# A change to a kernel

A Trainium2 kernel in raw Bass. Each change is traced through the code before it is run; then its result is given, and at the end why.

## The inputs

From the reference program:

~~~python
D_MODEL = 1024
BATCH = 1
SEQ = 512
DEPTH = 1
N_HEADS = 8
HEAD_DIM = 64
ATTN_WIDTH = N_HEADS * HEAD_DIM
IDX_HEADS = 4
IDX_DIM = 64
TOPK_MAX = 256
Q_BLOCK = 128
POOL_WINDOWS = (2, 4, 8, 16)
POOL_GROUPS = 4
POOL_GROUP_DIM = 128
POOL_WIDTH = POOL_GROUPS * POOL_GROUP_DIM
D_FF = 2816
CONV_WIDTH = 3
EPS = 1e-6
N_MOD = 6
IN_SIZES = (ATTN_WIDTH, ATTN_WIDTH, ATTN_WIDTH,
            IDX_HEADS * IDX_DIM, IDX_DIM, IDX_HEADS,
            POOL_WIDTH,
            D_MODEL, D_MODEL)
IN_TOTAL = sum(IN_SIZES)
kernel_name = "hybrid_dsa_pool_convffn_block"
_drawn_inputs = setup_inputs
def setup_inputs(seed: int = 0) -> dict:
    key = jax.random.key(seed)
    ks = jax.random.split(key, 20)
    f = jnp.float32
    D = D_MODEL
    nrm = lambda k, shape, fan: jax.random.normal(k, shape, f) * (fan ** -0.5)
    return {
        "x": jax.random.normal(ks[0], (BATCH, SEQ, D), f),
        "c": jax.random.normal(ks[1], (BATCH, D), f),
        "w_ada": nrm(ks[2], (DEPTH, D, N_MOD * D), D) * 0.5,
        "b_ada": jax.random.normal(ks[3], (DEPTH, N_MOD * D), f) * 0.02,
        "norm1_g": 1.0 + 0.05 * jax.random.normal(ks[4], (DEPTH, D), f),
        "w_in": nrm(ks[5], (DEPTH, D, IN_TOTAL), D),
        "q_norm_g": 1.0 + 0.05 * jax.random.normal(ks[6], (DEPTH, HEAD_DIM), f),
        "k_norm_g": 1.0 + 0.05 * jax.random.normal(ks[7], (DEPTH, HEAD_DIM), f),
        "w_attn_br": nrm(ks[8], (DEPTH, ATTN_WIDTH, D), ATTN_WIDTH),
        "w_pool_grp": nrm(ks[9], (DEPTH, POOL_GROUPS, POOL_GROUP_DIM, POOL_GROUP_DIM), POOL_GROUP_DIM),
        "pool_scale": 1.0 + 0.1 * jax.random.normal(ks[10], (DEPTH, POOL_WIDTH), f),
        "w_pool_br": nrm(ks[11], (DEPTH, POOL_WIDTH, D), POOL_WIDTH),
        "w_out": nrm(ks[12], (DEPTH, D, D), D),
        "norm2_g": 1.0 + 0.05 * jax.random.normal(ks[13], (DEPTH, D), f),
        "w_up": nrm(ks[14], (DEPTH, D, 2 * D_FF), D),
        "conv_w": nrm(ks[15], (DEPTH, CONV_WIDTH, 2 * D_FF), CONV_WIDTH),
        "conv_b": jax.random.normal(ks[16], (DEPTH, 2 * D_FF), f) * 0.02,
        "w_down": nrm(ks[17], (DEPTH, D_FF, D), D_FF),
    }
def setup_inputs(seed=0):
    import zlib
    import numpy as np
    out = dict(_drawn_inputs(seed))
    spreads = {}
    factors = {'norm1_g': 3.005,
     'q_norm_g': 8.0,
     'k_norm_g': 8.0,
     'pool_scale': 3.569,
     'norm2_g': 3.736,
     'conv_b': 8.0}
    for name, (base, spread) in spreads.items():
        noise = np.random.default_rng([zlib.crc32(name.encode()), seed]).standard_normal(out[name].shape)
        drawn = base * np.exp(spread * noise) if base else spread * noise
        out[name] = __import__('jax').numpy.asarray(drawn.astype(out[name].dtype))
    for name, factor in factors.items():
        out[name] = (out[name] * factor).astype(out[name].dtype)
    return out
~~~

## The kernel

This version passes the check below. Parts that the changes do not touch are left out, as marked.

~~~python
from contextlib import ExitStack
import concourse.bass as bass
from concourse import mybir
F32 = mybir.dt.float32
F32R = mybir.dt.float32r
ALU = mybir.AluOpType
ACT = mybir.ActivationFunctionType
AX_X = mybir.AxisListType.X
P = 128
S, D, FF = 512, 1024, 2816
H, HD = 8, 64
IH = 4
TOPK = 128
TAPS = 3
EPS = 1e-6
NT = S // P
KD = D // P
KA = H * HD // P
KF = FF // P
# ... lines 20 to 22 left out
C_Q, C_K, C_V, C_QI, C_KI = 0, 512, 1024, 1536, 1792
C_U = C_KI + HD + IH
# ... lines 25 to 37 left out
NPAIRS = offset(NT)
STEPS = NT * H
SLOTS = STEPS + 5
ORDER = (0, 3, 1, 2)
FILLERS = tuple((kind, m + n) for kind, m in (("gp", 2), ("pb", 0), ("gp", 4), ("pb", 2), ("gp", 6), ("pb", 4),
                                              ("pb", 6), ("ga", 0), ("ga", 2)) for n in range(2))
MC, WC = 480, NT * 2 * H
ROW_LOADS = 11
ROW_TURN = {1: 0, 3: 1, 4: 2, 2: 3, 5: 4}
THREE = ((0, 0), (0, 1), (1, 0))
HALVES = (slice(0, S // 2), slice(S // 2, S))
def index_steps(n):
    return range(IH * (n - 1), IH * n) if n else ()
def step_of(t):
    pair, r = divmod(t, 2 * NT)
    return 2 * pair + r % 2, ORDER[r // 2]
def finished(t):
    pair, e = divmod(t - 2 * NT - 3, 2 * NT)
    return (pair, e) if pair >= 0 and e < 2 else None
# ... lines 57 to 63 stand in the diff
}
class Schedule:
    def __init__(self):
        self.items = []
        self.last_use = []
        self.open = {}
        self.units = []
        self.item_of = []
        self.unit = {}
        self.chunk = {}
        self.bank = []
        self.ring = -1
        self.home = []
        self.ringed = 0
        self.before = []
        self.drains = []
    def stage(self, w, columns, k0, k1, chunks):
        self.items.append(("w", w, columns, k0, k1, chunks))
        self.last_use.append(None)
# ... lines 83 to 108 left out
        self.before.append(max((k for k in range(n) if self.bank[k] == at), default=None))
# ... lines 110 to 125 left out
def schedule():
    s = Schedule()
    for kind, n in (("qi", 2), ("kw", 1), ("q", KA), ("u", KA), ("v", KA)):
# ... lines 129 to 158 left out
def build_layer(nc, x, c, w_ada, b_ada, norm1_g, w_in, q_norm_g, k_norm_g, w_attn_br, w_pool_grp, pool_scale,
# ... lines 160 to 175 left out
    with ExitStack() as ctx:
# ... lines 177 to 194 left out
        qgain = place("qgain", [P, 1], F32)
# ... lines 196 to 200 left out
        alibi = place("alibi", [P, NT * H], F32)
        wi = place("wi", [P, NT * IH], F32)
        top8 = place("top8", [P, NT, 8], F32)
        smax = place("smax", [P, STEPS], F32)
        sbias = place("sbias", [P, STEPS], F32)
        ssum = place("ssum", [P, STEPS], F32)
        sinv = place("sinv", [P, STEPS], F32)
        hT_at = at[0]
        hT = place("hT", [P, 2, KD, S], F32R)
        K1 = 1024
        base = at[0]
        assert base + 107 * K1 + 32 <= nc.sbuf_usable_end, (base, nc.sbuf_usable_end)
        def arena(name, shape, dt, kb):
            return place(name, shape, dt, base + int(kb * K1))
        xT = arena("xT", [P, KD, S], F32, 0)
        rows = arena("rows", [P, 3, P], F32, 20)
        crow = arena("crow", [KD, P], F32, 22)
        mrow = arena("mrow", [1, D], F32, 32)
        junk = arena("junk", [P, 2, D], F32, 24)
# ... lines 220 to 234 stand in the diff
        dsel = arena("dsel", [P, NPAIRS], F32, 88)
        iscore = arena("iscore", [P, NPAIRS - P], F32, 93)
        work = arena("work", [P, NPAIRS - P], F32, 97.5)
        relu = arena("relu", [P, 2, S], F32, 102)
        kroot = arena("kroot", [P, KA, S], F32, 16)
        u = [arena(f"u{n}", [P, PAD + S], F32, 64 + 2.0625 * n) for n in range(2)]
        wsum = [arena(f"wsum{n}", [P, PAD + S], F32, 68.125 + 2.0625 * n) for n in range(2)]
        pmean = [arena(f"pmean{n}", [P, S], F32, 72.25 + 2 * n) for n in range(2)]
        pooled = [arena(f"pooled{n}", [P, 2, S], F32R, (103, 80)[n]) for n in range(2)]
        mix = arena("mix", [P, 2, KA, S], F32R, 48)
        ypool = arena("ypool", [P, KD, S], F32, 64)
        pT = arena("pT", [P, 2, 2, S], F32R, 80)
        logit = arena("logit", [P, 2, S], F32, 93)
        prob = arena("prob", [P, 3, S], F32, 97)
        macc = arena("macc", [P, D], F32, 103)
        nrm = arena("nrm", [P, 2, S], F32, 97)
        diag = arena("diag", [P, NT, P], F32, 101)
        eps = arena("eps", [P, 1], F32, 107)
        gate_row = arena("gate_row", [P, D], F32, 97)
# ... lines 254 to 270 left out
        banks = [ctx.enter_context(nc.psum_tensor(f"bank{n}", [P, S], F32)) for n in range(8)]
        SC, PT, OB = banks[3:5], banks[5:7], banks[7]
        HEADS = (OB, banks[2])
        TURN = ((SC[1], PT[0]), (PT[1], OB))
# ... lines 275 to 278 left out
        def sem(name):
            return ctx.enter_context(nc.semaphore(name))
# ... lines 281 to 296 left out
        drained = {"act": sem("drained_act"), "dve": sem("drained_dve")}
        act_step = sem("act_step")
        dve_step = sem("dve_step")
# ... lines 300 to 306 left out
        mean_ok = sem("mean_ok")
        root_ok = sem("root_ok")
        diag_ok = sem("diag_ok")
        root_b = sem("root_b")
        mod_sum = sem("mod_sum")
        mod_first = sem("mod_first")
        mod_row = sem("mod_row")
        mod_turn = sem("mod_turn")
        mod_col = sem("mod_col")
        mod_ok = sem("mod_ok")
        n_ok = sem("n_ok")
        h_hi = sem("h_hi")
        h_lo = sem("h_lo")
        sq_ok = sem("sq_ok")
        sq_used = sem("sq_used")
        qk_mean = sem("qk_mean")
        qk_root = sem("qk_root")
        qk_inv = sem("qk_inv")
# ... lines 325 to 332 stand in the diff
        wi_ok = sem("wi_ok")
        i_dot = sem("i_dot")
        i_relu = sem("i_relu")
        i_sum = sem("i_sum")
        sel_ok = sem("sel_ok")
        v_t = sem("v_t")
        v_hi = sem("v_hi")
        v_lo = sem("v_lo")
        w_step = sem("w_step")
        w_ok = sem("w_ok")
        pad_ok = sem("pad_ok")
        p_ok = sem("p_ok")
        p_hi = sem("p_hi")
        p_lo = sem("p_lo")
        linear = sem("linear")
        score = sem("score")
        logit_ok = sem("logit_ok")
        bias_ok = sem("bias_ok")
# ... lines 351 to 385 left out
            def did(self, ins, signal=None):
                signal = self.step if signal is None else signal
                self.n[id(signal)] = self.n.get(id(signal), 0) + 1
                ins.then_inc(signal, 1)
                self.last = (signal, self.n[id(signal)])
                return self.last
# ... lines 392 to 394 left out
        def bank(name):
            return banks[sch.bank[sch.chunk[name]]]
        def await_chunk(eng, name):
            eng.wait_ge(used, sch.unit[name] + 1)
        def await_drained(eng, name):
            who, n = drained_count[sch.chunk[name]]
            eng.wait_ge(drained[who], n)
        def await_bank(eng, name):
            before = sch.before[sch.chunk[name]]
            if before is not None:
                who, n = drained_count[before]
                eng.wait_ge(drained[who], n)
# ... lines 407 to 434 left out
        def _(sp):
# ... lines 436 to 469 left out
            for r, src in ((V_Q, q_norm_g), (V_K, k_norm_g)):
                for half in range(2):
                    sp.dma_start(rows[r:r + 1, 0, half * HD:(half + 1) * HD], src).then_inc(rows_in, 16)
# ... lines 473 to 509 left out
        def _(pool):
# ... lines 511 to 524 left out
            pool.affine_select(out=halves[:, 0:1], in_=halves[:, 0:1], compare_op=ALU.is_gt, fill=0.0, base=HD,
                               pattern=[[0, 1]], channel_multiplier=-1).then_inc(consts, 1)
            pool.affine_select(out=halves[:, 1:2], in_=halves[:, 1:2], compare_op=ALU.is_ge, fill=0.0, base=-HD,
# ... lines 528 to 531 left out
            def low_parts(upto):
                while summed[0] < upto:
# ... lines 534 to 537 left out
                    pool.tensor_tensor(unit_split(n, 1), unit_source(n), unit_split(n, 0).bitcast(F32),
                                       ALU.subtract).then_inc(low, 1)
                    summed[0] += 1
            adds = [0]
            def window_sums(g):
                pool.wait_ge(drained["act"], drained_count[sch.chunk["u", g]][1])
                if g:
                    pool.wait_ge(p_ok, g)
                if g < 2:
                    pool.memset(u[g][:, 0:PAD], 0.0).then_inc(pad_ok, 1)
                    pool.wait_ge(pad_ok, g + 1)
                src, have = u[g % 2], 1
                while have < WINDOWS[g]:
                    if have > 1:
                        pool.wait_ge(w_step, adds[0])
                    dst = wsum[0] if src is not wsum[0] else wsum[1]
                    last = 2 * have == WINDOWS[g]
                    ins = pool.tensor_tensor(dst[:, 2 * have - 1:], src[:, 2 * have - 1:],
                                             src[:, have - 1:PAD + S - have], ALU.add)
                    if last:
                        ins.then_inc(w_ok, 1)
                    else:
                        ins.then_inc(w_step, 1)
                        adds[0] += 1
                    src, have = dst, 2 * have
            def pooled_low(g):
# ... lines 564 to 573 stand in the diff
            window_sums(0)
            through(("v", 0))
            window_sums(1)
            pooled_low(0)
            through(("v", 1))
            window_sums(2)
            through(("v", 2))
            pooled_low(1)
            window_sums(3)
            through(("mg", 1))
            through(("k", 2))
            pooled_low(2)
# ... lines 586 to 596 stand in the diff
            me = Progress(act, act_step)
            made = [0]
            def high_parts(upto):
                while made[0] < min(upto, len(sch.units)):
                    n = made[0]
                    if sch.item_of[n] is None:
                        act.wait_ge(wgrp_in, 16)
                    else:
                        await_item(act, sch.item_of[n])
                    if unit_before(n) is not None:
                        act.wait_ge(used, unit_before(n) + 1)
                        act.wait_ge(low, unit_before(n) + 1)
                    me.did(act.activation(unit_split(n, 0), unit_source(n), ACT.Copy), high)
                    made[0] += 1
            def chunk(name):
                await_chunk(act, name)
                high_parts(sch.unit[name] + 1 + NRING)
            act.wait_ge(c_t, 1)
            me.did(act.activation(csil[:, :], banks[2][:, 0:KD], ACT.Silu), c_silu)
            act.wait_ge(x_in, 16 * NT)
            for t in range(NT):
                if t >= 2:
                    act.wait_ge(x_sum, t - 1)
                me.did(act.activation(junk[:, t % 2, :], xtok[:, t, :], ACT.Square,
                                      accum_out=tstat[:, 0, t:t + 1]), x_sum)
            for k in range(KD):
                if k % 2 == 0:
                    act.wait_ge(x_t, k + 1)
                    me.did(act.activation(xT[:, k, :], (SC + PT)[k % 4][:, :], ACT.Copy), x_kept[0])
            act.wait_ge(mean_ok, 1)
            me.did(act.activation(tstat[:, 2, :], tstat[:, 1, :], ACT.Sqrt), root_ok)
            for half in range(2):
                act.wait_ge(mod_first, 1)
                me.did(act.activation(mrow[:, half * S:(half + 1) * S], banks[half][0:1, :], ACT.Copy), mod_row)
            high_parts(NRING)
            act.wait_ge(mod_ok, 2)
            for k in range(KD):
                act.wait_ge(n_ok, k + 1)
# ... lines 635 to 646 stand in the diff
                if n >= 2:
                    act.wait_ge(i_sum, n - 1)
                me.did(act.activation(relu[:, n % 2, 0:(i + 1) * P], SC[n % 2][:, 0:(i + 1) * P], ACT.Relu,
                                      scale=HD ** -0.5), i_relu)
            def squared(n, name):
                if n >= 2:
                    act.wait_ge(sq_used, n - 1)
                me.did(act.activation(sq[:, n % 2, :], bank(name)[:, :], ACT.Square), sq_ok)
            for m in range(KA):
                for k in index_steps(m)[:3]:
# ... lines 657 to 663 stand in the diff
                act.wait_ge(v_t, m + 1)
                me.did(act.activation(vS[:, :, 0, 2 * m:2 * m + 2, :],
                                      PT[m % 2][:, :].rearrange("p (t h d) -> p t h d", t=NT, h=2), ACT.Copy), v_hi)
            def v_raw(m):
                chunk(("v", m))
                if m >= 2:
                    act.wait_ge(v_t, m - 1)
                me.did(act.activation(vraw[:, m % 2, :], bank(("v", m))[:, :], ACT.Copy), drained["act"])
            def mixed(g):
                name = ("mg", g)
                chunk(name)
                me.did(act.activation(mix[:, 0, g, :], bank(name)[:, :], ACT.Copy,
                                      scale=vec[:, V_POOL + g:V_POOL + g + 1]), part_hi)
            def k_spread(m):
                src = stat[:, 2, :].rearrange("p (t h) -> p t h", h=2 * H)[:, :, H + 2 * m:H + 2 * m + 2]
                if m == 0:
# ... lines 680 to 688 stand in the diff
                    act.wait_ge(p_ok, g - 1)
                me.did(act.activation(u[g % 2][:, PAD:PAD + S], bank(("u", g))[:, :], ACT.Copy), drained["act"])
            def pooled_high(g):
                act.wait_ge(p_ok, g + 1)
                if g >= 2:
                    act.wait_ge(used, sch.unit["mg", g - 2] + 1)
                me.did(act.activation(pooled[g % 2][:, 0, :], pmean[g % 2][:, :], ACT.Copy), p_hi)
            def k_raw(m):
                chunk(("k", m))
                squared(KA + m, ("k", m))
                me.did(act.activation(kraw[:, m, :], bank(("k", m))[:, :], ACT.Copy), drained["act"])
            def pool_gate(m):
                chunk(("gp", m))
                me.did(act.activation(ypool[:, m, :], bank(("gp", m))[:, :], ACT.Tanh, scale=0.5), drained["act"])
            u_raw(0)
            u_raw(1)
            pooled_high(0)
            u_raw(2)
            u_raw(3)
            pooled_high(1)
            v_raw(0)
            v_raw(1)
            v_high(0)
            v_raw(2)
            v_high(1)
            v_raw(3)
            v_high(2)
            k_raw(0)
            v_high(3)
            mixed(0)
            pooled_high(2)
            k_raw(1)
            mixed(1)
            pooled_high(3)
            k_raw(2)
            mixed(2)
            k_raw(3)
            act.wait_ge(qk_mean, 1)
            me.did(act.activation(stat[:, 1, :], stat[:, 0, :], ACT.Sqrt), qk_root)
# ... lines 728 to 748 stand in the diff
                if n == 0:
                    act.wait_ge(used, sch.unit["pb", KD - 1] + 1)
                if n >= 4:
                    act.wait_ge(m_ok, n - 3)
                me.did(act.activation(tga[:, n % 4, :], bank(("ga", n))[:, :], ACT.Tanh, scale=0.5), drained["act"])
            for t in range(SLOTS):
                if finished(t) is not None:
                    m, e = finished(t)
                    act.wait_ge(pv_ok, t - 4)
                    me.did(act.activation(qT[e * HD:(e + 1) * HD, 0, m, :], HEADS[e][0:HD, :], ACT.Copy), head_hi)
                if t < STEPS:
                    if t + 1 < STEPS:
                        alibi_terms(t + 1)
                    h, i = step_of(t)
                    n = (i + 1) * P
                    act.wait_ge(bias_ok, t + 1)
                    if t >= 3:
                        act.wait_ge(prob_t, t - 2)
                    r = i * 2 * H + h
                    me.did(act.activation(prob[:, t % 3, 0:n], logit[:, t % 2, 0:n], ACT.Exp,
                                          bias=sbias[:, t:t + 1], scale=stat[:, 2, r:r + 1],
                                          accum_out=ssum[:, t:t + 1]), exp_ok)
                if 3 <= t < STEPS + 3:
# ... lines 772 to 775 left out
                    me.did(act.activation(pT[:, (t - 3) % 2, 0, 0:n], PT[(t - 3) % 2][:, 0:n], ACT.Copy), pt_hi)
# ... lines 777 to 793 left out
            def merged_high(m):
                act.wait_ge(m_ok, m + 1)
                me.did(act.activation(merged[:, 0, m, :], msum[:, m % 2, :], ACT.Copy, scale=0.5), m_hi)
# ... lines 797 to 815 left out
            def token_root(t):
                act.wait_ge(x2_sum, t + 1)
                me.did(act.activation(tstat[:, 2, t:t + 1], tstat[:, 1, t:t + 1], ACT.Sqrt, bias=eps[:, 0:1],
                                      scale=1.0 / D), x2_root)
            def scaled(t):
# ... lines 821 to 823 left out
                for half in range(2):
                    cols = slice(half * S, (half + 1) * S)
                    me.did(act.activation(xs[:, t % 2, cols], xtok[:, t, cols], ACT.Copy, scale=tstat[:, 3, t:t + 1]),
                           xs_ok)
            def h2_high(t, half):
                ks = slice(half * KD // 2, (half + 1) * KD // 2)
                act.wait_ge(full_ok, 2 * t + half + 1)
                me.did(act.activation(hT[:, 0, ks, t * P:(t + 1) * P], full[:, t % 2, ks, :], ACT.Copy), h2_hi)
# ... lines 832 to 852 left out
            def last_tap(kind, m, y):
                col = m if kind == "ua" else KF + m
                chunk((kind, m))
                me.did(act.activation(y[:, m % 2, :], bank((kind, m))[:, :], ACT.Identity,
                                      bias=conv[:, TAPS * 2 * KF + col:TAPS * 2 * KF + col + 1],
                                      scale=conv[:, (TAPS - 1) * 2 * KF + col:(TAPS - 1) * 2 * KF + col + 1]), y_tap)
            def gu_high(m):
                act.wait_ge(g_ok, m + 1)
                me.did(act.activation(guT[:, 0, m, :], ya[:, m % 2, :], ACT.Copy), gu_hi)
# ... lines 862 to 875 left out
        def _(dve):
# ... lines 877 to 879 left out
            def vectors():
# ... lines 881 to 885 left out
                me.did(dve.tensor_scalar(qgain[:, :], vec[:, V_Q:V_Q + 1], HD ** -0.5, None, ALU.mult), vecs)
                dve.wait_ge(consts, 12)
                me.did(dve.reciprocal(invn[:, :], invn[:, :]))
            def mod_row_of(j, k):
# ... lines 890 to 909 left out
                if k == 0:
                    if j == 2:
                        dve.wait_ge(used, sch.unit["mg", KA - 2] + 1)
                    if j == 5:
                        dve.wait_ge(gate_sum, 2)
                    me.did(dve.tensor_scalar(acc[:, :], row, csil[:, 0:1], None, ALU.mult), mod_sum)
                else:
                    dve.wait_ge(mod_sum, KD * ROW_TURN[j] + k)
                    me.did(dve.scalar_tensor_tensor(out=acc[:, :], in0=row, scalar=csil[:, k:k + 1],
                                                    in1=acc[:, :], op0=ALU.mult, op1=ALU.add), mod_sum)
# ... lines 920 to 922 left out
            def mod_vector(j):
# ... lines 924 to 931 left out
                if j in (1, 4):
                    me.settle()
                    gain = vec[:, V_NORM1:V_NORM1 + KD] if j == 1 else vec[:, V_NORM2:V_NORM2 + KD]
                    me.did(dve.scalar_tensor_tensor(out=gs[:, j // 4, :], in0=mod[:, j * KD:(j + 1) * KD], scalar=1.0,
                                                    in1=gain, op0=ALU.add, op1=ALU.mult), gain_ok)
            def gate_vector(n):
                dve.wait_ge(gate_in, 16 * (n + 1))
                dve.wait_ge(gate_sum, 2 * (n + 1))
                for half in range(2):
                    cols = slice(half * S, (half + 1) * S)
                    me.did(dve.tensor_tensor(gate_row[:, cols], gate_banks(n)[half][:, :], gate_row[:, cols],
                                             ALU.add), gate_ok)
            def roots():
                me.did(dve.tensor_scalar(tstat[:, 1, :], tstat[:, 0, :], 1.0 / D, EPS, ALU.mult, ALU.add), mean_ok)
# ... lines 946 to 948 left out
                for t in range(NT):
                    last = me.did(dve.tensor_scalar(diag[:, t, :], ident[:, :], tstat[:, 3, t:t + 1], None, ALU.mult),
                                  diag_ok)
            def norm():
                dve.wait_ge(root_b, 1)
                me.settle()
                def low_part(k):
                    dve.wait_ge(h_hi, k + 1)
                    me.did(dve.scalar_tensor_tensor(
                        out=hT[:, 1, k, :], in0=nrm[:, k % 2, :], scalar=mod[:, k:k + 1],
                        in1=hT[:, 0, k, :].bitcast(F32), op0=ALU.add, op1=ALU.subtract), h_lo)
                for k in range(KD):
                    if k >= 2:
                        dve.wait_ge(h_lo, k - 1)
                    me.did(dve.scalar_tensor_tensor(out=nrm[:, k % 2, :], in0=xT[:, k, :], scalar=gs[:, 0, k:k + 1],
                                                    in1=SC[0][:, :], op0=ALU.mult, op1=ALU.mult), n_ok)
                    if k:
                        low_part(k - 1)
                low_part(KD - 1)
            dve.wait_ge(c_silu, 1)
            for k in range(1, KD, 2):
                dve.wait_ge(x_t, k + 1)
                me.did(copy_of(xT[:, k, :], (SC + PT)[k % 4][:, :]), x_kept[1])
                if k == 3:
                    mod_rows(1, 0)
            dve.wait_ge(x_sum, NT)
            roots()
            vectors()
            for q in range(1, KD // 2):
                mod_rows(1, q)
            mod_vector(1)
            mod_vector(0)
            dve.wait_ge(x_kept[0], KD // 2)
            norm()
            mod_rows(3, 0)
# ... lines 984 to 998 stand in the diff
                return tensor[:, offset(i) - P:offset(i + 1) - P]
            def index_sum(n):
                i, h = n // IH + 1, n % IH
                acc = row_of(iscore, i)
                dve.wait_ge(i_relu, n + 1)
                me.settle()
                w = wi[:, i * IH + h:i * IH + h + 1]
                r = relu[:, n % 2, 0:(i + 1) * P]
                if h == 0:
                    me.did(dve.tensor_scalar(acc, r, w, None, ALU.mult), i_sum)
                else:
                    me.did(dve.scalar_tensor_tensor(out=acc, in0=r, scalar=w, in1=acc, op0=ALU.mult, op1=ALU.add),
                           i_sum)
                if h == IH - 1:
                    me.settle()
                    me.did(dve.tensor_tensor(acc[:, i * P:], acc[:, i * P:], cap[:, :], ALU.min))
            rounds = [0]
            def top_rounds(n):
                for _ in range(n):
                    src = work if rounds[0] else iscore
                    me.settle()
                    found = [me.did(dve.max(top8[:, i, :], row_of(src, i))) for i in range(1, NT)]
                    for i in range(1, NT):
                        me.settle(found[i - 1])
                        me.did(dve.match_replace(out=row_of(work, i), in_to_replace=top8[:, i, :],
                                                 in_values=row_of(src, i), imm_value=TAKEN))
                    rounds[0] += 1
# ... lines 1026 to 1035 stand in the diff
            def v_low(m):
                dve.wait_ge(v_hi, m + 1)
# ... lines 1038 to 1044 stand in the diff
                                                op0=ALU.mult, op1=ALU.subtract), drained["dve"])
            def pool_mean(g):
                window = WINDOWS[g]
                src, own, mean = wsum[g % 2], u[g % 2], pmean[g % 2]
                dve.wait_ge(w_ok, g + 1)
                if g >= 2:
                    dve.wait_ge(p_lo, g - 1)
                me.did(dve.scalar_tensor_tensor(out=mean[:, window - 1:], in0=src[:, PAD + window - 1:],
                                                scalar=1.0 / window, in1=own[:, PAD + window - 1:],
                                                op0=ALU.mult, op1=ALU.subtract))
                me.did(dve.tensor_tensor(mean[:, 0:window - 1], src[:, PAD:PAD + window - 1], invn[:, 0:window - 1],
                                         ALU.mult))
                me.settle()
                me.did(dve.tensor_tensor(mean[:, 0:window - 1], mean[:, 0:window - 1], own[:, PAD:PAD + window - 1],
                                         ALU.subtract), p_ok)
            def k_normed(m):
                dve.wait_ge(kroot_t, m + 1)
                me.did(dve.scalar_tensor_tensor(out=kraw[:, m, :], in0=kraw[:, m, :], scalar=vec[:, V_K:V_K + 1],
                                                in1=(SC + PT)[m][:, :], op0=ALU.mult, op1=ALU.mult), kn_ok)
# ... lines 1064 to 1082 left out
            for i in range(1, NT):
                me.did(dve.tensor_scalar(dsel[:, offset(i):offset(i + 1)], row_of(work, i), TAKEN_BELOW, BIG,
                                         ALU.is_gt, ALU.mult))
# ... lines 1086 to 1090 left out
            dve.wait_ge(sq_used, 2 * KA)
            me.did(dve.tensor_scalar(stat[:, 0, :], OB[:, 0:NT * 2 * H], 1.0 / HD, EPS, ALU.mult, ALU.add), qk_mean)
            dve.wait_ge(qk_root, 1)
            me.did(dve.reciprocal(stat[:, 2, :], stat[:, 1, :]), qk_inv)
            for h in range(H):
                me.did(dve.tensor_scalar(alibi[:, :].rearrange("p (t h) -> p h t", h=H)[:, h, :],
                                         stat[:, 1, :].rearrange("p (t h) -> p h t", h=2 * H)[:, h, :],
                                         -slope(h), None, ALU.mult))
            k_normed(0)
            mixed(KA - 1)
# ... lines 1101 to 1103 left out
            for t in range(SLOTS):
                if t < STEPS:
# ... lines 1106 to 1108 left out
                    dve.wait_ge(score, t + 1)
                    me.did(dve.tensor_tensor_reduce(logit[:, t % 2, 0:n], logit[:, t % 2, 0:n], SC[t % 2][:, 0:n],
# ... lines 1111 to 1113 left out
                    me.did(dve.tensor_scalar(sbias[:, t:t + 1], smax[:, t:t + 1], stat[:, 2, r:r + 1], -1.0,
                                             ALU.mult, ALU.mult), bias_ok)
                if 1 <= t < STEPS + 1:
# ... lines 1117 to 1120 left out
                    me.did(dve.tensor_scalar(prob[:, (t - 1) % 3, 0:n], prob[:, (t - 1) % 3, 0:n],
                                             sinv[:, t - 1:t], None, ALU.mult), prob_ok)
                if 3 <= t < STEPS + 3:
# ... lines 1124 to 1126 left out
                    low_of(pT[:, slot, 1, 0:n], PT[slot][:, 0:n], pT[:, slot, 0, 0:n], pt_lo)
                if finished(t) is not None:
                    m, e = finished(t)
                    r = slice(e * HD, (e + 1) * HD)
                    dve.wait_ge(head_hi, 2 * m + e + 1)
                    low_of(qT[r, 1, m, :], HEADS[e][0:HD, :], qT[r, 0, m, :], head_lo)
                if t and filler(t - 1)[1] == "low" and filler(t - 1)[0][0] == "pb":
# ... lines 1134 to 1136 left out
                    dve.wait_ge(drained["act"], drained_count[sch.chunk["gp", m]][1])
                    me.did(dve.scalar_tensor_tensor(out=ypool[:, m, :], in0=ypool[:, m, :], scalar=1.0,
                                                    in1=bank(name)[:, :], op0=ALU.add, op1=ALU.mult),
                           drained["dve"])
            def merged_low(m):
                dve.wait_ge(m_hi, m + 1)
                me.did(dve.scalar_tensor_tensor(out=merged[:, 1, m, :], in0=msum[:, m % 2, :], scalar=0.5,
                                                in1=merged[:, 0, m, :].bitcast(F32), op0=ALU.mult, op1=ALU.subtract),
                       m_lo)
            for m in range(KD):
# ... lines 1147 to 1149 left out
                dve.wait_ge(drained["act"], drained_count[sch.chunk["ga", m]][1])
                if m >= 2:
                    dve.wait_ge(m_lo, m - 1)
                me.did(dve.scalar_tensor_tensor(out=msum[:, m % 2, :], in0=tga[:, m % 4, :], scalar=1.0,
                                                in1=bank(("ab", m))[:, :], op0=ALU.add, op1=ALU.mult), drained["dve"])
# ... lines 1155 to 1163 left out
            def residual(n, half, t, done, waits, into, signal):
                cols = slice(half * S, (half + 1) * S)
                dve.wait_ge(done, waits)
                me.did(dve.tensor_tensor(into[0], banks[sch.bank[sch.chunk[n, half, t]]][:, :], gate_row[:, cols],
                                         ALU.mult), drained["dve"])
                me.settle()
                me.did(dve.tensor_tensor(into[1], into[0], xtok[:, t, cols], ALU.add), signal)
            def wo_residual(half, t):
                cols = slice(half * S, (half + 1) * S)
# ... lines 1173 to 1186 left out
            def h2_full(t, half):
                dve.wait_ge(xs_t, 2 * t + half + 1)
                for k in range(half * KD // 2, (half + 1) * KD // 2):
                    me.did(dve.tensor_scalar(full[:, t % 2, k, :], TURN[t % 2][half][:, k % 4 * P:(k % 4 + 1) * P],
                                             gs[:, 1, k:k + 1], mod[:, 3 * KD + k:3 * KD + k + 1],
                                             ALU.mult, ALU.add), full_ok if k % 4 == 3 else None)
            def h2_low(t):
                for half in range(2):
                    ks = slice(half * KD // 2, (half + 1) * KD // 2)
                    dve.wait_ge(h2_hi, 2 * t + half + 1)
                    me.did(dve.tensor_tensor(hT[:, 1, ks, t * P:(t + 1) * P], full[:, t % 2, ks, :],
                                             hT[:, 0, ks, t * P:(t + 1) * P].bitcast(F32), ALU.subtract), h2_lo)
# ... lines 1199 to 1215 left out
            def first_taps(kind, m, y):
                col = m if kind == "ua" else KF + m
                dve.wait_ge(y_tap, 2 * m + (1 if kind == "ua" else 2))
                for back in (1, 2):
# ... lines 1220 to 1222 left out
                    me.did(dve.scalar_tensor_tensor(out=y[:, m % 2, back:], in0=bank((kind, m))[:, 0:S - back],
                                                    scalar=w, in1=y[:, m % 2, back:], op0=ALU.mult, op1=ALU.add),
                           drained["dve"] if back == 2 else None)
            def gu_low(m):
                dve.wait_ge(gu_hi, m + 1)
                low_of(guT[:, 1, m, :], ya[:, m % 2, :], guT[:, 0, m, :], gu_lo)
            for m in range(KF):
# ... lines 1230 to 1235 left out
                me.did(dve.tensor_tensor(ya[:, m % 2, :], ya[:, m % 2, :], yb[:, m % 2, :], ALU.mult), g_ok)
# ... lines 1237 to 1251 left out
        def _(pe):
            def high_products(n, out_bank, rhs, tokens=slice(0, S)):
# ... lines 1254 to 1259 left out
            def low_products(n, out_bank, rhs, tokens=slice(0, S), signal=used):
# ... lines 1261 to 1268 left out
            def tile_products(n, out_bank, rows_of, t, k0, first, last):
                pe.wait_ge(high, n + 1)
                pe.wait_ge(low, n + 1)
                for r in range(sch.units[n][0]):
                    for a, b in THREE:
                        mm = pe.matmul(out_bank[:, :], rows_of[:, a, k0 + r, t * P:(t + 1) * P],
                                       unit_split(n, b)[:, r, :], start=first and r == 0 and (a, b) == THREE[0],
                                       stop=last and r == 1 and (a, b) == THREE[-1])
# ... lines 1277 to 1303 left out
            for k in range(KD):
                if k >= 4:
                    pe.wait_ge(x_kept[k % 2], (k - 4) // 2 + 1)
                for t in range(NT):
                    mm = pe.transpose((SC + PT)[k % 4][:, t * P:(t + 1) * P], xtok[:, t, k * P:(k + 1) * P],
                                      ident[:, :])
                mm.then_inc(x_t, 1)
            def spread_roots():
                pe.wait_ge(diag_ok, NT)
                for t in range(NT):
                    mm = pe.matmul(SC[0][:, t * P:(t + 1) * P], ones[:, :], diag[:, t, :], start=True, stop=True)
# ... lines 1315 to 1351 left out
            spread_roots()
            for q in range(1, KD // 2):
                pe.wait_ge(ada_in[q][0], 16)
                row_products(q, ada_first[q][0], banks[0:2])
            mod_columns(1)
            row_turn(mrow, banks[2], 1)
            pe.wait_ge(mod_ok, 2)
            first_products((("qi", 0), ("qi", 1)), 0, 2)
            product(("kw", 0), hT)
            def wi_turn():
                pe.wait_ge(wi_row, 1)
                for t in range(NT):
                    mm = pe.transpose(OB[:, WC + t * IH:WC + (t + 1) * IH], wiT[0:IH, t * P:(t + 1) * P],
                                      ident[0:IH, 0:IH])
                mm.then_inc(wi_t, 1)
            def index_dots(n):
                i, h = n // IH + 1, n % IH
                if n == 0:
# ... lines 1370 to 1382 stand in the diff
                    pe.wait_ge(wi_ok, 1)
                for t in range(NT):
                    mm = pe.matmul(OB[:, t * 2 * H + 2 * n:t * 2 * H + 2 * n + 2], sq[:, n % 2, t * P:(t + 1) * P],
                                   halves[:, :], start=True, stop=True)
                mm.then_inc(sq_used, 1)
            for n in range(KA):
                if n == 0:
                    product(("q", n), hT)
                    wi_turn()
                else:
                    await_bank(pe, ("q", n))
                    high_products(sch.unit["q", n], bank(("q", n)), hT)
                    index_dots(index_steps(n)[0])
                    low_products(sch.unit["q", n], bank(("q", n)), hT)
                    index_dots(index_steps(n)[2])
                    squares(n - 1)
            def v_turn(m):
                pe.wait_ge(drained["act"], drained_count[sch.chunk["v", m]][1])
# ... lines 1401 to 1407 left out
            def k_turn(m):
# ... lines 1409 to 1411 left out
                for t in range(NT):
                    mm = pe.transpose((SC + PT)[m][:, t * P:(t + 1) * P], kroot[:, m, t * P:(t + 1) * P], ident[:, :])
# ... lines 1414 to 1418 left out
            squares(KA - 1)
            mod_columns(3)
            for g in range(1, KA):
# ... lines 1422 to 1425 left out
            for m in range(1, KA):
# ... lines 1427 to 1429 left out
            v_turn(KA - 1)
            for m in range(1, KA):
                group(m - 1)
                product(("k", m), hT)
                squares(KA + m - 1)
            await_bank(pe, ("gp", 0))
            high_products(sch.unit["gp", 0], bank(("gp", 0)), hT)
            squares(2 * KA - 1)
            low_products(sch.unit["gp", 0], bank(("gp", 0)), hT)
            group(KA - 1)
            k_turn(0)
            k_turn(1)
            await_bank(pe, ("gp", 1))
            high_products(sch.unit["gp", 1], bank(("gp", 1)), hT)
            k_turn(2)
            k_turn(3)
            low_products(sch.unit["gp", 1], bank(("gp", 1)), hT)
            for t in range(SLOTS - 1):
# ... lines 1448 to 1465 stand in the diff
                    if t < 5:
                        pe.wait_ge(kn_ok, t)
                    else:
                        pe.wait_ge(pt_lo, t - 4)
                    for j in range(i + 1):
                        mm = pe.transpose(PT[(t - 3) % 2][:, j * P:(j + 1) * P],
                                          prob[:, (t - 3) % 3, j * P:(j + 1) * P], ident[:, :])
                    mm.then_inc(prob_t, 1)
                if filler(t):
                    name, part = filler(t)
                    if part == "high":
                        await_bank(pe, name)
                    (high_products if part == "high" else low_products)(
                        sch.unit[name], bank(name), mix if name[0] == "pb" else hT)
                if 4 <= t < STEPS + 4:
                    h, i = step_of(t - 4)
                    pe.wait_ge(pt_lo, t - 3)
                    if t - 4 == 1:
                        who, n = drained_count[max(k for k in range(sch.chunk[FILLERS[0]]) if sch.bank[k] == 2)]
                        pe.wait_ge(drained[who], n)
                    if (t - 4) % (2 * NT) < 2 and h >= 2:
                        pe.wait_ge(head_lo, h - 1)
                    for j in range(i + 1):
                        for a, b in THREE:
                            mm = pe.matmul(HEADS[h % 2][0:HD, i * P:(i + 1) * P], vS[:, j, a, h, :],
# ... lines 1491 to 1494 left out
            for m in range(0, KD, 2):
                for n in (m, m + 1):
                    product(("ab", n), qT)
# ... lines 1498 to 1599 left out
~~~

## The check

Each version is built for the chip and then run in the instruction-level simulator with its race detector on. The run must end, and the outputs must be finite and agree with the reference within bounds. A version can fail by a data race, a semaphore race, a deadlock, NaN or inf, wrong values, a read of memory that it has not written, or a refusal by the build. The simulator fills memory that was never written with NaN and refuses most reads of bytes that still belong to an earlier tile.

## Change 1, to the kernel above

~~~diff
--- before.py
+++ after.py
@@ -57,7 +57,7 @@
 def filler(t):
     return FILLERS[t // 2], "low" if t % 2 else "high"
 SOURCES = {
-    "qi": ("in", C_QI, KD, "dve", 2), "kw": ("in", C_KI, KD, "dve", 1), "q": ("in", C_Q, KD, "dve", 2),
+    "qi": ("in", C_QI, KD, "act", 2), "kw": ("in", C_KI, KD, "act", 1), "q": ("in", C_Q, KD, "act", 2),
     "u": ("in", C_U, KD, "act", 2), "v": ("in", C_V, KD, "act", 2), "k": ("in", C_K, KD, "act", 2),
     "gp": ("in", C_GP, KD, "act", 2), "ga": ("in", C_GA, KD, "act", 2), "pb": ("pb", 0, KA, "dve", 4),
     "ab": ("ab", 0, KA, "dve", 4),
@@ -220,15 +220,15 @@
         ada_first = [[place(f"ada{q}_{j}", [P, 2, D], F32,
                             hT_at + n * 8 * K1 if n < 4 else base + (36, 44, 52, 64)[n - 4] * K1)
                       for j, n in enumerate((2 * q, 2 * q + 1))] for q in range(KD // 2)]
+        query = arena("query", [P, KA, S], F32, 0)
         qT = arena("qT", [P, 2, KA, S], F32R, 0)
-        kT = arena("kT", [P, 2, KA, S], F32R, 16)
         vS = arena("vS", [P, NT, 2, H, HD], F32R, 32)
         kraw = arena("kraw", [P, KA, S], F32, 24)
         sq = arena("sq", [P, 2, S], F32, 84)
         dist = arena("dist", [P, S], F32, 78)
         wgrp = arena("wgrp", [P, KA, P], F32, 62)
-        qiT = arena("qiT", [P, 2, 2, S], F32R, 64)
-        kiT = arena("kiT", [P, 2, S], F32R, 72)
+        qiT = arena("qiT", [P, 2, S], F32, 64)
+        kiT = arena("kiT", [P, S], F32, 72)
         vraw = arena("vraw", [P, 2, S], F32, 93)
         wiT = arena("wiT", [P, S], F32, 97)
         cap = arena("cap", [P, P], F32, 60)
@@ -325,8 +325,6 @@
         kroot_ok = sem("kroot_ok")
         kroot_t = sem("kroot_t")
         kn_ok = sem("kn_ok")
-        k_hi = sem("k_hi")
-        k_lo = sem("k_lo")
         part_hi = sem("part_hi")
         wi_t = sem("wi_t")
         wi_row = sem("wi_row")
@@ -564,10 +562,6 @@
                 pool.wait_ge(p_hi, g + 1)
                 pool.tensor_tensor(pooled[g % 2][:, 1, :], pmean[g % 2][:, :], pooled[g % 2][:, 0, :].bitcast(F32),
                                    ALU.subtract).then_inc(p_lo, 1)
-            def k_low(m):
-                pool.wait_ge(k_hi, m + 1)
-                pool.tensor_tensor(kT[:, 1, m, :], kraw[:, m, :], kT[:, 0, m, :].bitcast(F32),
-                                   ALU.subtract).then_inc(k_lo, 1)
             def through(name):
                 low_parts(sch.unit[name] + 1)
             through(("u", 3))
@@ -586,11 +580,7 @@
             through(("k", 3))
             pooled_low(3)
             through(("gp", 1))
-            k_low(0)
-            k_low(1)
             through(("gp", 2))
-            k_low(2)
-            k_low(3)
             low_parts(len(sch.units))
         @block.scalar
         def _(act):
@@ -635,12 +625,12 @@
                 me.did(act.activation(hT[:, 0, k, :], nrm[:, k % 2, :], ACT.Identity, bias=mod[:, k:k + 1]), h_hi)
             for m in range(2):
                 chunk(("qi", m))
-                me.did(act.activation(qiT[:, 0, m, :], bank(("qi", m))[:, :], ACT.Copy), part_hi)
+                me.did(act.activation(qiT[:, m, :], bank(("qi", m))[:, :], ACT.Copy), drained["act"])
             chunk(("kw", 0))
             b = bank(("kw", 0))
             me.did(act.activation(wiT[0:IH, :], b[HD:HD + IH, :], ACT.Copy), wi_row)
-            me.did(act.activation(kiT[0:HD, 0, :], b[0:HD, :], ACT.Copy), part_hi)
-            me.did(act.activation(kiT[HD:P, 0, :], b[0:HD, :], ACT.Copy), part_hi)
+            me.did(act.activation(kiT[0:HD, :], b[0:HD, :], ACT.Copy))
+            me.did(act.activation(kiT[HD:P, :], b[0:HD, :], ACT.Copy), drained["act"])
             def index_relu(n):
                 i = n // IH + 1
                 act.wait_ge(i_dot, n + 1)
@@ -657,7 +647,8 @@
                     index_relu(k)
                 chunk(("q", m))
                 squared(m, ("q", m))
-                me.did(act.activation(qT[:, 0, m, :], bank(("q", m))[:, :], ACT.Copy, scale=qgain[:, 0:1]), part_hi)
+                me.did(act.activation(query[:, m, :], bank(("q", m))[:, :], ACT.Copy, scale=qgain[:, 0:1]),
+                       drained["act"])
                 for k in index_steps(m)[3:]:
                     index_relu(k)
             def v_high(m):
@@ -680,9 +671,6 @@
                     act.wait_ge(qk_inv, 1)
                 me.did(act.activation(kroot[:, m, :].rearrange("p (t h d) -> p t h d", t=NT, h=2),
                                       src.unsqueeze(3).to_broadcast([P, NT, 2, HD]), ACT.Copy), kroot_ok)
-            def k_high(m):
-                act.wait_ge(kn_ok, m + 1)
-                me.did(act.activation(kT[:, 0, m, :], kraw[:, m, :], ACT.Copy), k_hi)
             def u_raw(g):
                 chunk(("u", g))
                 if g >= 2:
@@ -728,21 +716,18 @@
             for m in range(KA):
                 k_spread(m)
             pool_gate(0)
-            k_high(0)
             mixed(KA - 1)
-            k_high(1)
             def alibi_terms(t):
                 h, i = step_of(t)
                 n = (i + 1) * P
                 if t == 0:
                     act.wait_ge(sel_ok, NT - 1)
+                    act.wait_ge(kn_ok, 1)
                 if t >= 2:
                     act.wait_ge(exp_ok, t - 1)
                 me.did(act.activation(logit[:, t % 2, 0:n], dsel[:, offset(i):offset(i + 1)], ACT.Copy,
                                       scale=alibi[:, i * H + h:i * H + h + 1]), linear)
             alibi_terms(0)
-            k_high(2)
-            k_high(3)
             pool_gate(1)
             def gate(n):
                 chunk(("ga", n))
@@ -984,15 +969,8 @@
             mod_rows(3, 1)
             def low_of(out_ap, full, hi, signal):
                 me.did(dve.tensor_tensor(out_ap, full, hi.bitcast(F32), ALU.subtract), signal)
-            for m in range(2):
-                dve.wait_ge(part_hi, m + 1)
-                low_of(qiT[:, 1, m, :], bank(("qi", m))[:, :], qiT[:, 0, m, :], drained["dve"])
             mod_rows(3, 2)
             mod_rows(3, 3)
-            dve.wait_ge(part_hi, 4)
-            b = bank(("kw", 0))
-            me.did(dve.tensor_tensor(kiT[HD:P, 1, :], b[0:HD, :], kiT[0:HD, 0, :].bitcast(F32), ALU.subtract))
-            low_of(kiT[0:HD, 1, :], b[0:HD, :], kiT[0:HD, 0, :], drained["dve"])
             dve.wait_ge(wi_t, 1)
             me.did(dve.tensor_scalar(wi[:, :], OB[:, WC:WC + NT * IH], IH ** -0.5, None, ALU.mult), wi_ok)
             def row_of(tensor, i):
@@ -1026,10 +1004,6 @@
             for n in range(KA):
                 for k in index_steps(n)[:3]:
                     index_sum(k)
-                dve.wait_ge(part_hi, 4 + n + 1)
-                me.did(dve.scalar_tensor_tensor(out=qT[:, 1, n, :], in0=bank(("q", n))[:, :], scalar=qgain[:, 0:1],
-                                                in1=qT[:, 0, n, :].bitcast(F32), op0=ALU.mult, op1=ALU.subtract),
-                       drained["dve"])
                 for k in index_steps(n)[3:]:
                     index_sum(k)
                 mod_rows(4, n)
@@ -1038,7 +1012,7 @@
                 low_of(vS[:, :, 1, 2 * m:2 * m + 2, :], PT[m % 2][:, :].rearrange("p (t h d) -> p t h d", t=NT, h=2),
                        vS[:, :, 0, 2 * m:2 * m + 2, :], v_lo)
             def mixed(g):
-                dve.wait_ge(part_hi, 4 + KA + g + 1)
+                dve.wait_ge(part_hi, g + 1)
                 me.did(dve.scalar_tensor_tensor(out=mix[:, 1, g, :], in0=bank(("mg", g))[:, :],
                                                 scalar=vec[:, V_POOL + g:V_POOL + g + 1],
                                                 in1=mix[:, 0, g, :].bitcast(F32),
@@ -1370,13 +1344,10 @@
                     await_drained(pe, ("kw", 0))
                 else:
                     pe.wait_ge(i_relu, n)
-                for a, b in THREE:
-                    for e in range(2):
-                        r = slice(e * HD, (e + 1) * HD)
-                        mm = pe.matmul(SC[e][:, 0:(i + 1) * P], qiT[r, a, h // 2, i * P:(i + 1) * P],
-                                       kiT[r, b, 0:(i + 1) * P], start=(a, b) == (0, 0), stop=a == 1)
-                        if a == 1:
-                            mm.then_inc(i_dot, 1)
+                for e in range(2):
+                    r = slice(e * HD, (e + 1) * HD)
+                    pe.matmul(SC[e][:, 0:(i + 1) * P], qiT[r, h // 2, i * P:(i + 1) * P], kiT[r, 0:(i + 1) * P],
+                              start=True, stop=True).then_inc(i_dot, 1)
             def squares(n):
                 pe.wait_ge(sq_ok, n + 1)
                 if n == 0:
@@ -1448,18 +1419,13 @@
                 if t < STEPS and t % 2 == 0:
                     h, i = step_of(t)
                     if t % (2 * NT) == 0:
-                        pe.wait_ge(k_lo, h // 2 + 1)
-                    if t == 0:
-                        pe.wait_ge(kn_ok, 2)
-                    else:
+                        pe.wait_ge(kn_ok, max(h // 2 + 1, 2))
+                    if t:
                         pe.wait_ge(logit_ok, t)
-                    for a, b in THREE:
-                        for e in range(2):
-                            r = slice(e * HD, (e + 1) * HD)
-                            mm = pe.matmul(SC[e][:, 0:(i + 1) * P], qT[r, a, h // 2, i * P:(i + 1) * P],
-                                           kT[r, b, h // 2, 0:(i + 1) * P], start=(a, b) == (0, 0), stop=a == 1)
-                            if a == 1:
-                                mm.then_inc(score, 1)
+                    for e in range(2):
+                        r = slice(e * HD, (e + 1) * HD)
+                        pe.matmul(SC[e][:, 0:(i + 1) * P], query[r, h // 2, i * P:(i + 1) * P],
+                                  kraw[r, h // 2, 0:(i + 1) * P], start=True, stop=True).then_inc(score, 1)
                 if 3 <= t < STEPS + 3:
                     i = step_of(t - 3)[1]
                     pe.wait_ge(prob_ok, t - 2)
~~~

### Trace

**1. The diff in order.**
- `SOURCES`: `qi`, `kw` and `q` change drain owner from "dve" to "act". This moves their `drained_count` entries and every `await_bank` behind them.
- Arena: `query` [P,4,512] F32 added at 0 KiB over `qT`. `kT` (16 to 32) removed. `qiT` shrinks to 64..68, `kiT` to 72..74.
- Semaphores `k_hi`, `k_lo` removed, with Pool `k_low` and ACT `k_high`.
- ACT: qi, kw and q copies write F32 tiles and increment `drained["act"]`. `alibi_terms(0)` gains `wait_ge(kn_ok, 1)`.
- DVE: low parts of qi, kw, q removed. `mixed` waits `part_hi` at g+1.
- PE: `index_dots` and scores use one F32 matmul per head. Scores read `query` and `kraw`, behind `kn_ok`.

**2. Drain counts.** Does ACT increment `drained["act"]` once per chunk, in chunk order? The printed schedule order is qi(2), kw(1), q(4), u, v. ACT issues qi0 (1), qi1 (2), kw (3), q0..q3 (4..7), then `u_raw(0)` (8). The kw chunk has three reads of its bank: `wiT` with `wi_row`, `kiT[0:HD]` with the step semaphore, and `kiT[HD:P]` with `drained["act"]`. Only the last counts, so the chunk gives one. The Trainium skill's tensor page calls ACT's queue strict FIFO, but issue order alone is not completion. Its PSUM page ties updates to instruction completion, and a later ACT instruction follows earlier ones through that FIFO. The old DVE code had the same two-write shape, which is not proof by itself; the point is carried to the last step. Lines 160 to 175, which compute counts, are left out. The Pool line `drained_count[sch.chunk["u", g]][1]` reads the table, so it shifts along with it.

**3. Bank release.** For q, ACT first does `squared(m, ...)`, reading the bank, then the `query` copy with the increment. DVE no longer reads that bank. The increment comes after both readers, so `await_bank` by the next user covers them.

**4. part_hi.** Old count: 2 for qi, 2 for kw, 4 for q, then mixed. Now only `mixed(g)` increments it: 1, 2, 3, 4. DVE waits g+1, so mixed(0) waits 1 and mixed(3) waits 4. It agrees in all printed uses.

**5. Index operands.** Who writes `qiT` and `kiT` before the first dot? `index_dots(0)` does `await_drained(pe, ("kw", 0))`, now act ≥ 3, which is later than qi0 (1) and qi1 (2). Both halves of `kiT` are written. Rows e=1 use `qiT[64:128]` and `kiT[64:128]`, the same start partition. Outputs go to SC[0] and SC[1], different banks, so row tiles do not share a bank. Moving width is at most (3+1)*128 = 512, one bank. F32 operands on PE are already used in `ones`/`diag` and the transposes. Each call increments `i_dot` twice; six calls give 12 = 3*IH, matching `i_dot, n + 1` for n = 11.

**6. What the old dve wait also ordered.** PE used to pass index_dots(0) only after DVE had finished norm and mod_rows(3,3). Could SC[0], read by `norm` on DVE, now be overwritten early? The qi and kw products multiply `hT`, whose low part for k=7 is `h_lo` 8, issued on DVE after the last `n_ok` read of SC[0]. ACT's qi0 drain follows a product that consumes those low parts; the exact wait sits in left-out lines (1254 to 1268 and the first products), but the low part cannot be a valid operand without it. SC[1] was read by the x copies, earlier still. ACT's relu(0) at 102..104 can now precede mod_rows(3,3); the buffers of those rows are left out. `diag` (101..103) is read by `spread_roots` before the qi products. For `macc` (103..107): mod_columns(3) runs on PE after all index steps, so row 3 could not survive there beside relu even before. No printed buffer conflicts.

**7. Bytes at 64..76.** `u[0]` starts at 64 over `qiT`. `u_raw(0)` comes on ACT after the last index_relu, which waited `i_dot` 12. Pool's memset and `wsum` writes wait for u's drain. `pmean` at 72.25 overlaps `kiT` and waits `w_ok`, behind the same chain. All reads of `qiT` and `kiT` are finished by then.

**8. query against qT.** `query[:, m, :]` occupies 2m..2m+2 KiB, exactly the bytes of `qT[:, 0, m, :]`. Head outputs write there at `finished(t)`: t = 11 gives pair 0, e 0, after `pv_ok` 7. Scores of pair 0 are steps 0..7, issued by PE at t = 0, 2, 4, 6. Is a read of pair 0 outstanding? The probability for step 7 needs its score, and the PV product of steps up to 6 follows scores 6 and 7, issued together at t=6. For t = 12, `pv_ok` 8. Last pair: t = 35 and 36, within SLOTS = 37, after all scores. `qT[:, 1, m]` lies at 8..16, outside `query`. The `ab` products read qT, filled in full by head_hi and head_lo. `xT` (0..16) was consumed by `norm` before any q product.

**9. kraw as key.** `k_normed(m)` writes `kraw[:, m, :]` in place and increments `kn_ok`. PE waits `max(h // 2 + 1, 2)`: t=0 gives 2, t=8 gives 2 (pair 1 needs 2), t=16 gives 3, t=24 gives 4. The value 2 at t=0 also frees SC[0] and SC[1], which k_turn(0) and k_turn(1) filled. PT[0] and PT[1] are guarded by `wait_ge(kn_ok, t)` at t=3 and 4. `kroot` (16..24) no longer shares bytes with keys. Nothing printed writes 24..32 during attention. `query` reaches PE through `v_turn`'s wait on an act drain later than 7.

**10. Score counts.** Two increments per even t, 32 in all, matching `score, t + 1`. Before t=2, `logit_ok` 2 frees both SC banks; `if t:` keeps this at 8, 16, 24 beside the kn_ok wait.

**11. Lost ACT waits.** `k_high(0)` had ordered the `alibi` read after DVE's alibi writes. The new `kn_ok` 1 follows them, since k_normed(0) comes after the alibi loop on DVE. `pool_gate(1)` writes ypool at 66..68, over u buffers; `pooled_high(3)` already waited `p_ok` 4, after DVE's last read of u and Pool's sums. The `logit` write at 93 still waits `sel_ok` 3.

**12. Deadlock.** ACT at kn_ok 1 needs DVE k_normed(0), which needs PE k_turn(0), which needs `k_spread`, issued earlier on ACT. `mixed(3)` also precedes the wait on ACT. PE's gp0 products and group(3) precede k_turn(0); ACT issued pool_gate(0) and the pooled parts beforehand. No cycle. Removing Pool's k_low removes its waits on `k_hi` and its increments of `k_lo`, and PE's wait on `k_lo` is removed too.

**13. Values.** A plain F32 product replaces a three-term split product, so scores and top-k selection should not lose precision. The q scale is still applied once, and k_normed still applies gain and inverse root.

**14. Weighing.** No fault follows from the printed lines. The riskiest new access is PE reading `kraw` directly, closed by `pe.wait_ge(kn_ok, max(h // 2 + 1, 2))`. Next is `kiT[0:HD]`, closed by the kw drain that follows it on ACT's FIFO queue. What remains is unseen: row-3 staging against relu, and the left-out count code. A clean run is forecast.

Verdict before the run: it passes the check (chance of passing: 85 in 100).

### Result

The version passed the check. It also gave the right result on a Trainium2 chip.

## Why change 1 passed

A near version failed with a data race:

~~~text
RaceCondition: Single-core race (core 0)
READ(alibi_64) without proper synchronization with prior op WRITE(alibi_64) which is DVE instruction #201, but this READ is only synchronized with DVE instructions through #200.
Prior Instruction I-2471 : DVE TensorScalarPtr out=[dt.float32@alibi_64_set:[[32, 128], [8, 4]]] in=[dt.float32@stat_62_set+64:[[192, 128], [16, 4]], -0.5] op0=AluOpType.mult reverse0=False op1=AluOpType.bypass reverse1=False apply_transpose=False is_tensor_scalar_addr=False is_scalar_tensor_tensor=False is_tensor_tensor_scan=False negate_second_output=False  update:S[dve_step]++1
[cut]
~~~

From that version to this one:

~~~diff
--- before.py
+++ after.py
@@ -723,4 +723,5 @@
                 if t == 0:
                     act.wait_ge(sel_ok, NT - 1)
+                    act.wait_ge(kn_ok, 1)
                 if t >= 2:
                     act.wait_ge(exp_ok, t - 1)
~~~

The easiest break was ACT's first read of `alibi` in `alibi_terms(0)`. DVE writes that tile in eight `tensor_scalar` instructions, which signal only `dve_step`, straight after the reciprocal that signals `qk_inv`. `k_normed(0)` follows them on DVE and signals `kn_ok`. ACT and DVE are independent processors, so ACT needs a wait whose increment comes after these writes. The line is `act.wait_ge(kn_ok, 1)`.

In the kernel before the change, `k_high(0)` made that same wait before `alibi_terms(0)`. The near version lacks it, and its run reports a READ of `alibi` against DVE #201 while synchronized only through #200. The printed write has factor -0.5 and no column offset, the form of the h = 0 write. ACT's latest wait into that region is `act.wait_ge(qk_inv, 1)` in `k_spread`, so #200 is likely the reciprocal. `sel_ok` did not cover the write either, by the same message. One line separates the versions, so it is what prevents the race. The rule, that an increment covers only work up to its own instruction, comes from the code and the message. The passing version also gave the right result on the chip; the near version on a chip is not run.

The trace in hindsight. The forecast was right. Step 11 decided it: it names the ordering that `k_high(0)` gave to the `alibi` read and closes it with `kn_ok` 1, since `k_normed(0)` follows the alibi loop on DVE. That is the pair in the near version's message. Steps 2 and 6 rested partly on left-out lines: the code that fills `drained_count`, the waits of the first products, and the staging of row 3 beside `relu`. The pass settles these doubts for the checker, and the correct chip result shows no harm in that run. Step 14 ranked the direct `kraw` read first; the printed message concerns `alibi`.

To carry over. When a change removes a block that held a cross-engine wait, list every later read and write on that engine which the wait also covered, including tiles the block never touched, and find for each a wait whose increment follows the earlier access.
